# A change to a kernel

A Trainium2 kernel in Tile. Each change is traced through the code before it is run; then its result is given, and at the end why.

## The inputs

From the reference program:

~~~python
D_MODEL = 2048
BATCH = 1
SEQ = 512
DEPTH = 1
CHUNK = 64
D_MIX = D_MODEL
D_HGRN = D_MIX // 2
HGRN_HEAD_DIM = 128
HGRN_HEADS = D_HGRN // HGRN_HEAD_DIM
D_SSM = D_MIX - D_HGRN
SSM_HEAD_DIM = 64
SSM_HEADS = D_SSM // SSM_HEAD_DIM
SSM_GROUPS = 4
SSM_HPG = SSM_HEADS // SSM_GROUPS
SSM_STATE = 128
SSM_CONV = 4
SSM_CONV_DIM = D_SSM + 2 * SSM_GROUPS * SSM_STATE
D_IN_PROJ = 4 * D_HGRN + D_SSM + SSM_CONV_DIM + SSM_HEADS
D_FF = 5632
FFN_CONV = 3
N_MOD = 6
EPS = 1e-6
DT_MIN = 1e-3
DT_MAX = 1e-1
A_MIN = 1.0
A_MAX = 16.0
kernel_name = 'hybrid_hgrn2_ssd_convffn_adaln'
_first_inputs = setup_inputs
_narrow_inputs = setup_inputs
~~~

The reference program's inputs, by name, type and shape:

~~~text
x: float32 [1, 512, 2048]
c: float32 [1, 2048]
w_mod: float32 [1, 2048, 12288]
b_mod: float32 [1, 12288]
norm1_w: float32 [1, 2048]
w_in: float32 [1, 2048, 7184]
hgrn_lb: float32 [2, 1024]
hgrn_gnorm_w: float32 [1, 1024]
ssd_conv_w: float32 [1, 4, 2048]
ssd_conv_b: float32 [1, 2048]
ssd_dt_bias: float32 [1, 16]
ssd_a_log: float32 [1, 16]
ssd_d: float32 [1, 16]
ssd_norm_w: float32 [1, 1024]
w_out: float32 [1, 2048, 2048]
norm2_w: float32 [1, 2048]
ffn_w_up: float32 [1, 2048, 11264]
ffn_conv_w: float32 [1, 3, 11264]
ffn_conv_b: float32 [1, 11264]
ffn_w_down: float32 [1, 5632, 2048]
final_norm_w: float32 [2048]
~~~

## The kernel

This version passes the check below. Parts that the changes do not touch are left out, as marked.

~~~python
from contextlib import ExitStack
import concourse.bass as bass
from concourse import mybir
from concourse._compat import with_exitstack
from concourse.masks import make_identity
F32 = mybir.dt.float32
F32R = mybir.dt.float32r
I8 = mybir.dt.int8
AF = mybir.ActivationFunctionType
ALU = mybir.AluOpType
PSUM = bass.MemoryType.PSUM
P = 128
S = 512
NT = S // P
D = 2048
KT = D // P
DH = 1024
HEADS = 8
GROUPS = 4
HPG = 4
HD = 64
DFF = 5632
NF = DFF // P
EPS = 1e-6
C_Q, C_F, C_V, C_G, C_Z, C_X, C_B, C_C, C_DT = 0, 1024, 2048, 3072, 4096, 5120, 6144, 6656, 7168
SEGMENTS = ((0, 0, 2), (1, 0, 2), (2, 0, 4), (1, 2, 6), (0, 2, 8), (2, 4, 10), (1, 6, 12), (None, 0, 16),
            (2, 10, 16), (0, 8, 16), (1, 12, 16))
LEVELS = (1, 2, 4, 8, 16, 32, 64)
# ... lines 29 to 35 left out
):
# ... lines 37 to 40 left out
    cst = ctx.enter_context(tc.tile_pool(name="cst", bufs=1))
    big = ctx.enter_context(tc.tile_pool(name="big", bufs=15))
    wst = ctx.enter_context(tc.tile_pool(name="wst", bufs=5))
    modp = ctx.enter_context(tc.tile_pool(name="modp", bufs=2))
    tmp = ctx.enter_context(tc.tile_pool(name="tmp", bufs=9))
    sml = ctx.enter_context(tc.tile_pool(name="sml", bufs=3))
    psa = ctx.enter_context(tc.tile_pool(name="psa", bufs=6, space=PSUM))
    psm = ctx.enter_context(tc.tile_pool(name="psm", bufs=2, space=PSUM))
    uid = [0]
    def nm(s):
        uid[0] += 1
        return f"{s}_{uid[0]}"
    def E(dtype=F32, name="e", tag="e"):
        return big.tile([P, 2048], dtype, tag=tag, name=nm(name), bufs={"e": 13, "y": 2, "a": 2}[tag])
    def T(name="t", dtype=F32):
        return tmp.tile([P, 512], dtype, tag="t", name=nm(name))
    wide = [0]
    def ACC(name="acc"):
        if wide[0]:
            wide[0] += 1
            if wide[0] % 8 in (0, 1):
                return MIS(name)
        return psa.tile([P, 512], F32, tag="acc", name=nm(name))
    def MIS(name="mis"):
        return psm.tile([P, 512], F32, tag="mis", name=nm(name))
    def SM(cols, name="s"):
        return sml.tile([P, cols], F32, tag=f"s{cols}", name=nm(name))
    def CT(shape, name, dtype=F32):
        return cst.tile(shape, dtype, tag=name, name=name)
    V, A, G, PE = nc.vector, nc.scalar, nc.gpsimd, nc.tensor
    def bc(ap, shape):
        return ap.unsqueeze(len(ap.shape)).broadcast_to(shape)
    ident = CT([P, P], "ident")
    make_identity(nc, ident)
    ones = CT([P, P], "ones")
    V.memset(ones, 1.0)
    tri = CT([P, P], "tri")
    G.affine_select(out=tri, in_=ones, pattern=[[1, P]], base=0, channel_multiplier=-1,
                    compare_op=ALU.is_ge, fill=0.0)
    tri64 = CT([P, P], "tri64")
    V.tensor_copy(out=tri64, in_=tri)
    V.memset(tri64[0:64, 64:128], 0.0)
    suf = CT([P, P], "suf")
    G.affine_select(out=suf, in_=ones, pattern=[[-1, P]], base=-1, channel_multiplier=1,
                    compare_op=ALU.is_ge, fill=0.0)
    l1m = CT([P, P], "l1m")
    V.memset(l1m, 0.0)
    V.tensor_copy(out=l1m[0:64, 0:64], in_=suf[0:64, 0:64])
    V.tensor_scalar(out=l1m[64:128, 64:128], in0=tri[64:128, 64:128], scalar1=-1.0, scalar2=None, op0=ALU.mult)
    expo = CT([P, 32], "expo")
    V.memset(expo, -0.5)
    def vec_rows(parts, name, q=nc.gpsimd):
        rows = T(name + "r")
        r = 0
        for ap, k in parts:
            q.dma_start(out=rows[r:r + k, 0:P], in_=ap)
            r += k
        return rows, r, name
    def vec_t(rows, n, name):
        ps = MIS()
        PE.transpose(out=ps[:, 0:n], in_=rows[0:n, 0:P], identity=ident[0:n, 0:n])
        t = CT([P, n], name)
        V.tensor_copy(out=t, in_=ps[:, 0:n])
        return t
    def r1(ap):
        return ap.rearrange("o (r p) -> (o r) p", p=P)
    def r2(ap):
        return ap.rearrange("o w (r p) -> (o w r) p", p=P)
    rows_c = vec_rows([(r1(c), KT)], "cT", nc.sync)
    cT = vec_t(*rows_c)
    csig = SM(KT)
    A.activation(out=csig, in_=cT, func=AF.Sigmoid)
    V.tensor_tensor(out=cT, in0=cT, in1=csig, op=ALU.mult)
    def wchunk(dram, k0, nk, pieces):
        raw = wst.tile([P, 2, 512], F32, tag="raw", name=nm("raw"))
        hi = wst.tile([P, 2, 512], F32R, tag="hi", name=nm("whi"), bufs=2)
        lo = wst.tile([P, 2, 512], F32R, tag="lo", name=nm("wlo"), bufs=2)
        o = w = 0
        parts = []
        for c0, n in pieces:
# ... lines 121 to 123 left out
            if n < P:
                shp = [P, nk, HD // n, n]
                parts.append((hi[:, 0:nk, o:o + HD].rearrange("p k (r n) -> p k r n", n=n),
                              hi[:, 0:nk, o + HD:o + P].rearrange("p k (r n) -> p k r n", n=n),
                              raw[:, 0:nk, o:o + n].unsqueeze(2).broadcast_to(shp)))
            else:
                w = o + n
            o += n
        if w:
            parts.insert(0, (hi[:, 0:nk, 0:w], lo[:, 0:nk, 0:w], raw[:, 0:nk, 0:w]))
        with tc.high_priority(offset=600):
            for h_, l_, r_ in parts:
                A.copy(out=h_, in_=r_)
                V.tensor_tensor(out=l_, in0=r_, in1=h_.bitcast(F32), op=ALU.subtract)
        return hi, lo
    def mm3(ps, lh, ll, rh, rl, first, last):
        PE.matmul(out=ps, lhsT=lh, rhs=rh, start=first, stop=False)
        PE.matmul(out=ps, lhsT=lh, rhs=rl, start=False, stop=False)
        PE.matmul(out=ps, lhsT=ll, rhs=rh, start=False, stop=last)
    modT = CT([P, 80], "modT")
    MCOL = {0: 0, 1: 16, 3: 32, 4: 48, 2: 64}
    def mod_unit(part, j4):
        acc = modp.tile([P, 512], F32, tag="macc", name=nm("macc"))
        c0 = part * D + j4 * 512
        last = None
        for q in range(9):
            if q < 8:
                m = wst.tile([P, 2, 512], F32, tag="raw", name=nm("m"))
                nc.sync.dma_start(out=m, in_=wmod[q * 256:(q + 1) * 256, c0:c0 + 512].rearrange(
                    "(k p) n -> p k n", p=P))
            for k in range(2 if q else 0):
                kt = 2 * q - 2 + k
                if kt == 0:
                    V.tensor_scalar(out=acc, in0=last[:, k, :], scalar1=cT[:, kt:kt + 1], scalar2=None, op0=ALU.mult)
                else:
                    V.scalar_tensor_tensor(out=acc, in0=last[:, k, :], scalar=cT[:, kt:kt + 1], in1=acc,
                                           op0=ALU.mult, op1=ALU.add)
            last = m
            if q < 8:
                yield
        ps = MIS()
        if part == 5:
            PE.matmul(out=ps, lhsT=ones, rhs=acc, start=True, stop=True)
            g = gates[part][:, j4 * 512:(j4 + 1) * 512]
            V.tensor_tensor(out=g, in0=g, in1=ps, op=ALU.add)
        else:
            for i in range(4):
                PE.matmul(out=ps[:, i:i + 1], lhsT=acc[:, i * P:(i + 1) * P], rhs=ones[:, 0:1], start=True, stop=True)
            k = 4 * j4
            o = MCOL[part] + k
            V.tensor_tensor(out=modT[:, o:o + 4], in0=ps[:, 0:4], in1=bT[:, part * 16 + k:part * 16 + k + 4],
                            op=ALU.add)
            if part == 4:
                V.scalar_tensor_tensor(out=modT[:, o:o + 4], in0=modT[:, o:o + 4], scalar=1.0, in1=n2T[:, k:k + 4],
                                       op0=ALU.add, op1=ALU.mult)
        yield
    bg = []
    rate, credit = [0], [0]
    def tick(n=None):
        credit[0] += rate[0] if n is None else n
        while credit[0] >= 1:
            credit[0] -= 1
            while bg:
                if next(bg[0], "end") == "end":
                    bg.pop(0)
                else:
                    break
    def mod_pair(j2):
        acc = modp.tile([P, 512], F32, tag="macc", name=nm("macc"))
        for q in range(8):
            m = wst.tile([P, 2, 512], F32, tag="raw", name=nm("m"))
# ... lines 195 to 206 left out
        with tc.high_priority(offset=3000 if j2 else 0):
# ... lines 208 to 218 left out
    def gate_tile(part):
        g = E(name="gate", tag="a")
        nc.scalar.dma_start(out=g, in_=b_mod[0, part * D:(part + 1) * D].partition_broadcast(P))
        gates[part] = g
    def rstd_of(ssq, n, width):
        ms = SM(n, "ms")
        V.tensor_scalar(out=ms, in0=ssq, scalar1=1.0 / width, scalar2=EPS, op0=ALU.mult, op1=ALU.add)
        r = SM(n, "rstd")
        G.tensor_tensor(out=r, in0=ms, in1=expo[:, 0:n], op=ALU.pow)
        return r
    def rstd_bcast(rs):
        ps = MIS()
        for t in range(NT):
            PE.matmul(out=ps[:, t * P:(t + 1) * P], lhsT=rs[:, t:t + 1].broadcast_to([P, P]), rhs=ident,
                      start=True, stop=True)
        return ps
    def transposed_one(src, dst, k0, t, evac, ps, n=4):
        for j in range(n):
            PE.transpose(out=ps[:, j * P:(j + 1) * P], in_=src[:, (k0 + j) * P:(k0 + j + 1) * P], identity=ident)
        o = dst.rearrange("p (j s) -> p j s", j=4)[:, k0 % 4:k0 % 4 + n, t * P:(t + 1) * P]
        i = ps[:, 0:n * P].rearrange("p (j s) -> p j s", j=n)
        if evac % 2:
            A.copy(out=o, in_=i)
        else:
            V.tensor_copy(out=o, in_=i)
    def modulate(src, kt, rb, a, sh, hi, lo):
        t = T("hm")
        V.scalar_tensor_tensor(out=t, in0=src, scalar=a, in1=rb, op0=ALU.mult, op1=ALU.mult)
        A.activation(out=hi, in_=t, func=AF.Identity, bias=sh)
        V.scalar_tensor_tensor(out=lo, in0=t, scalar=sh, in1=hi.bitcast(F32), op0=ALU.add, op1=ALU.subtract)
    xs_ = [E(name="x") for _ in range(NT)]
    xT = [E(name="xT", tag="a" if q == 3 else "e") for q in range(4)]
    def x_load(t):
        nc.sync.dma_start(out=xs_[t], in_=xd[t * P:(t + 1) * P, :])
    xr = {}
    def x_rstd(t):
        ssq = SM(1, "ssq")
        A.activation(out=xbc[t].rearrange("p b s -> p (b s)"), in_=xs_[t], func=AF.Square, accum_out=ssq)
        ms = SM(1, "ms")
        xr[t] = r = SM(1, "rstd")
        A.activation(out=ms, in_=ssq, func=AF.Copy, scale=1.0 / D, bias=EPS)
        G.tensor_tensor(out=r, in0=ms, in1=expo[:, 0:1], op=ALU.pow)
    def x_norm(t):
        A.activation(out=xs_[t], in_=xs_[t], func=AF.Copy, scale=xr[t])
        for q in range(4):
            transposed_one(xs_[t], xT[q], 4 * q, t, q < 3, ACC())
# ... lines 265 to 267 left out
    def h_slot(kt):
        q, j = divmod(kt, 4)
        if j == 0:
            htiles[q] = (E(F32R, "hhi"), E(F32R, "hlo"))
        hi, lo = htiles[q]
        hhi[kt], hlo[kt] = hi[:, j * 512:(j + 1) * 512], lo[:, j * 512:(j + 1) * 512]
    def make_h1(kt):
        h_slot(kt)
        src = xT[kt // 4][:, (kt % 4) * 512:(kt % 4 + 1) * 512]
        t = T("hm")
        A.activation(out=t, in_=src, func=AF.Identity, scale=modT[:, 16 + kt:17 + kt], bias=modT[:, kt:kt + 1])
        A.copy(out=hhi[kt], in_=t)
        V.tensor_tensor(out=hlo[kt], in0=t, in1=hhi[kt].bitcast(F32), op=ALU.subtract)
    def make_h2(kt, src, rb):
        h_slot(kt)
        modulate(src, kt, rb, modT[:, 48 + kt:49 + kt], modT[:, 32 + kt:33 + kt], hhi[kt], hlo[kt])
    ytile = []
    def yv(t):
        return ytile[t // 2].rearrange("p (t f) -> p t f", t=2)[:, t % 2, :]
    xbc = {}
    def ssd_block(ps, g, which):
        ch = {0: 2 * g, 1: 2 * g + 1, 2: 8 + g, 3: 12 + g}[which]
        y = T("cy")
        A.activation(out=y, in_=ps, func=AF.Identity, scale=cwT[:, 48 + ch:49 + ch], bias=cbT[:, ch:ch + 1])
        for k in (1, 2, 3):
            V.scalar_tensor_tensor(out=y[:, k:], in0=ps[:, :S - k], scalar=cwT[:, (3 - k) * 16 + ch:(3 - k) * 16 + ch + 1],
                                   in1=y[:, k:], op0=ALU.mult, op1=ALU.add)
        A.activation(out=xbc[g][:, which, :], in_=y, func=AF.Silu)
    drm = ctx.enter_context(tc.tile_pool(name="drm", bufs=1, space=bass.MemoryType.DRAM))
    acrow = drm.tile([64, P], F32, tag="acrow", name="acrow")
# ... lines 298 to 300 left out
    e3 = CT([P, 3, 64], "e3")
    def ssd_dt(src):
        pt = MIS()
        for t in range(NT):
            PE.transpose(out=pt[:, t * P:(t + 1) * P], in_=src[:, t * P:(t + 1) * P], identity=ident)
        xb, e, z, z2, p = (T(s_)[:, 0:64] for s_ in ("xb", "en", "zz", "z2", "pp"))
        def c4(t_):
            return t_.rearrange("p (c h) -> p c h", c=4)
        V.tensor_tensor(out=c4(xb), in0=c4(pt)[:, :, 0:16], in1=dtb.unsqueeze(1).broadcast_to([P, 4, 16]), op=ALU.add)
        V.tensor_tensor(out=c4(xb), in0=c4(pt)[:, :, 64:80], in1=c4(xb), op=ALU.add)
        V.scalar_tensor_tensor(out=e, in0=xb, scalar=-1.0, in1=xb, op0=ALU.mult, op1=ALU.min)
        A.activation(out=e, in_=e, func=AF.Exp)
        V.tensor_scalar(out=z, in0=e, scalar1=2.0, scalar2=None, op0=ALU.add)
        V.reciprocal(out=z, in_=z)
        V.tensor_tensor(out=z, in0=z, in1=e, op=ALU.mult)
        V.tensor_tensor(out=z2, in0=z, in1=z, op=ALU.mult)
        V.tensor_scalar(out=p, in0=z2, scalar1=1.0 / 19, scalar2=None, op0=ALU.mult)
        for k in (17, 15, 13, 11, 9, 7, 5, 3):
            V.scalar_tensor_tensor(out=p, in0=p, scalar=1.0 / k, in1=z2, op0=ALU.add, op1=ALU.mult)
        V.scalar_tensor_tensor(out=p, in0=p, scalar=1.0, in1=z, op0=ALU.add, op1=ALU.mult)
        V.tensor_scalar(out=xb, in0=xb, scalar1=0.0, scalar2=None, op0=ALU.max)
        V.scalar_tensor_tensor(out=dtt, in0=p, scalar=2.0, in1=xb, op0=ALU.mult, op1=ALU.add)
        V.tensor_tensor(out=c4(dta), in0=c4(dtt), in1=an.unsqueeze(1).broadcast_to([P, 4, 16]), op=ALU.mult)
        pc = MIS()
        for i, m in enumerate((tri, suf, ones, tri64, l1m)):
            PE.matmul(out=pc[:, i * 64:(i + 1) * 64], lhsT=m, rhs=dta, start=True, stop=True)
        A.activation(out=e3.rearrange("p a b -> p (a b)"), in_=pc[:, 0:192], func=AF.Exp)
        V.tensor_scalar(out=negb[:, :, :, 0].rearrange("p h c -> p c h"),
                        in0=pc[:, 192:256].rearrange("p (c h) -> p c h", h=16),
                        scalar1=-1.0, scalar2=None, op0=ALU.mult)
        V.tensor_copy(out=negb[:, :, :, 1].rearrange("p h c -> p c h"),
                      in_=pc[:, 256:320].rearrange("p (c h) -> p c h", h=16))
        pr = MIS()
        PE.matmul(out=pr[0:64, 0:P], lhsT=dta, rhs=tri64, start=True, stop=True)
        ar = T("acr")
        V.tensor_copy(out=ar[0:64, 0:P], in_=pr[0:64, 0:P])
        nc.gpsimd.dma_start(out=acrow, in_=ar[0:64, 0:P])
    def ssd_mix(g):
# ... lines 339 to 342 left out
        dt3 = dtt.rearrange("p (c h) -> p c h", h=16)
        hs = slice(4 * g, 4 * g + 4)
        if not ytile:
            ytile.extend([E(name="y", tag="y"), E(name="y", tag="y")])
# ... lines 347 to 349 left out
        def ycols(cp):
            return ytile[cp].rearrange("p (t f) -> p t f", t=2)[:, :, g * 256:(g + 1) * 256]
        def h4(ap):
            return ap.rearrange("p c (h f) -> p c h f", h=4)
        ps = MIS()
        for t in range(NT):
            PE.matmul(out=ps[:, t * P:(t + 1) * P], lhsT=xb[:, 2, t * P:(t + 1) * P],
                      rhs=xb[:, 3, t * P:(t + 1) * P], start=True, stop=True)
            yield 0
        cbm = T("cbm")
        V.tensor_tensor(out=cbm.rearrange("p (c t) -> p c t", c=4), in0=ps.rearrange("p (c t) -> p c t", c=4),
                        in1=tri.unsqueeze(1).broadcast_to([P, 4, P]), op=ALU.mult)
        mt = {}
        def decay(h):
            hh = 4 * g + h
            m = mt[h] = T("mm")
            nc.gpsimd.dma_start(out=m.rearrange("p (c t) -> p c t", c=4),
                                in_=acrow.rearrange("(c h) t -> h c t", h=16)[hh].partition_broadcast(P))
            m8 = m.rearrange("p (a t) -> p a t", a=8)
            V.tensor_tensor(out=m8, in0=m8, in1=bc(negb[:, hh, :, :].rearrange("p c b -> p (c b)"), [P, 8, 64]),
                            op=ALU.add)
            V.tensor_scalar(out=m, in0=m, scalar1=0.0, scalar2=None, op0=ALU.min)
            A.activation(out=m, in_=m, func=AF.Exp)
            V.tensor_tensor(out=m, in0=m, in1=cbm, op=ALU.mult)
        decay(0)
        for cp in range(2):
            ps = MIS()
            for cc in range(2):
                for b in range(2):
                    t = 2 * cp + cc
                    PE.transpose(out=ps[:, cc * 256 + b * P:cc * 256 + (b + 1) * P], in_=xb[:, b, t * P:(t + 1) * P],
                                 identity=ident)
                    yield 0
            xv = ps.rearrange("p (c h f) -> p c h f", c=2, h=4)
            shp = [P, 2, 4, HD]
            c2 = slice(2 * cp, 2 * cp + 2)
            V.tensor_tensor(out=h4(xdt[:, c2, :]), in0=xv, in1=bc(dt3[:, c2, hs], shp), op=ALU.mult)
            V.tensor_tensor(out=h4(ycols(cp)), in0=xv,
                            in1=bc(dskip[:, hs].unsqueeze(1).broadcast_to([P, 2, 4]), shp), op=ALU.mult)
            V.tensor_tensor(out=h4(xdec[:, c2, :]), in0=h4(xdt[:, c2, :]), in1=bc(dec[:, c2, hs], shp), op=ALU.mult)
        bt = xb[:, 2, :].rearrange("p (c n) -> p c n", c=4)
        ps = MIS()
        for t in range(NT):
            PE.transpose(out=ps[:, t * P:(t + 1) * P], in_=xb[:, 2, t * P:(t + 1) * P], identity=ident)
            yield 0
        A.copy(out=bt, in_=ps.rearrange("p (c f) -> p c f", c=4))
        yield 3
        hst = []
        pst = None
        for cch in range(3):
            if cch % 2 == 0:
                pst = MIS()
            pc = pst[:, (cch % 2) * 256:(cch % 2 + 1) * 256]
            PE.matmul(out=pc, lhsT=bt[:, cch, :], rhs=xdec[:, cch, :], start=True, stop=True)
            yield 0
            hn = xb[:, cch // 2, (cch % 2) * 256:(cch % 2 + 1) * 256]
            if cch == 0:
                V.tensor_copy(out=hn, in_=pc)
            else:
                V.tensor_tensor(out=hn.rearrange("p (h f) -> p h f", h=4), in0=hst[-1].rearrange("p (h f) -> p h f", h=4),
                                in1=bc(cdb[:, cch, hs], [P, 4, HD]), op=ALU.mult)
                V.tensor_tensor(out=hn, in0=hn, in1=pc, op=ALU.add)
            hst.append(hn)
        for h in range(4):
            if h < 3:
                decay(h + 1)
            ps = MIS()
            for cch in range(4):
                PE.matmul(out=ps[:, cch * HD:(cch + 1) * HD], lhsT=mt[h][:, cch * P:(cch + 1) * P],
                          rhs=xdt[:, cch, h * HD:(h + 1) * HD], start=True, stop=True)
                yield 0
            for cp in range(2):
                yh = ycols(cp)[:, :, h * HD:(h + 1) * HD]
                V.tensor_tensor(out=yh, in0=yh, in1=ps[:, cp * 128:(cp + 1) * 128].rearrange("p (t f) -> p t f", t=2),
                                op=ALU.add)
            if h < 3:
                ps = MIS()
                cch = h + 1
                PE.matmul(out=ps[:, 0:256], lhsT=xb[:, 3, cch * P:(cch + 1) * P], rhs=hst[h], start=True, stop=True)
                t = T("yo")[:, 0:256]
                V.tensor_tensor(out=t.rearrange("p (h f) -> p h f", h=4),
                                in0=ps[:, 0:256].rearrange("p (h f) -> p h f", h=4),
                                in1=bc(eac[:, cch, hs], [P, 4, HD]), op=ALU.mult)
                yo = yv(cch)[:, g * 256:(g + 1) * 256]
                V.tensor_tensor(out=yo, in0=yo, in1=t, op=ALU.add)
                yield 0
    otile = []
    vtiles = {}
    orstd = CT([P, 8, 4], "orstd")
    def ov(t):
        return otile[t // 2].rearrange("p (t f) -> p t f", t=2)[:, t % 2, :]
    def hgrn_f(ps, h, f, k):
        A.activation(out=f, in_=ps, func=AF.Sigmoid)
        V.tensor_scalar(out=f, in0=f, scalar1=omlT[:, h:h + 1], scalar2=lbT[:, h:h + 1], op0=ALU.mult, op1=ALU.add)
        A.activation(out=k, in_=ps, func=AF.Sigmoid, scale=-1.0)
        V.tensor_scalar(out=k, in0=k, scalar1=omlT[:, h:h + 1], scalar2=None, op0=ALU.mult)
    def hgrn_q(ps):
        q = T("q")
        A.activation(out=q, in_=ps, func=AF.Sigmoid)
        V.tensor_tensor(out=q, in0=q, in1=ps, op=ALU.mult)
        return q
    def hgrn_mix(h, f, k, q):
        vt = vtiles[h // 4].rearrange("p (c n) -> p c n", c=4)[:, :, (h % 4) * P:(h % 4 + 1) * P]
        ps = MIS()
        for cch in range(4):
            sl = slice(cch * P, (cch + 1) * P)
            PE.matmul(out=ps[:, sl], lhsT=k[:, sl], rhs=q[:, sl], start=True, stop=True)
            yield 0
        att = T("att")
        V.tensor_tensor(out=att.rearrange("p (c t) -> p c t", c=4), in0=ps.rearrange("p (c t) -> p c t", c=4),
                        in1=ident.unsqueeze(1).broadcast_to([P, 4, P]), op=ALU.mult)
        V.tensor_tensor(out=q, in0=q, in1=f, op=ALU.mult)
        yield 2
        tcur = f
        for lv in LEVELS:
            nb = S // (2 * lv)
            ps = MIS()
            npc = P // (2 * lv)
            qv = q.rearrange("p (b two j) -> p b two j", two=2, j=lv)
            kv = k.rearrange("p (b two j) -> p b two j", two=2, j=lv)
            for cch in range(4):
                PE.matmul(out=ps[:, cch * 64:(cch + 1) * 64], lhsT=k[:, cch * P:(cch + 1) * P],
                          rhs=qv[:, cch * npc:(cch + 1) * npc, 1, :], start=True, stop=True)
                if cch < 3:
                    yield 0
            tv = tcur.rearrange("p (b two) -> p b two", two=2)
            V.tensor_tensor(out=qv[:, :, 1, :], in0=qv[:, :, 1, :], in1=bc(tv[:, :, 0], [P, nb, lv]), op=ALU.mult)
            V.tensor_tensor(out=kv[:, :, 0, :], in0=kv[:, :, 0, :], in1=bc(tv[:, :, 1], [P, nb, lv]), op=ALU.mult)
            av = att.rearrange("p (b two j) -> p b two j", two=2, j=lv)[:, :, 1, :]
            V.copy_predicated(out=av, mask=lmask[lv].rearrange("p (b j) -> p b j", j=lv),
                              data=ps[:, 0:256].rearrange("p (b j) -> p b j", j=lv))
            V.tensor_tensor(out=tv[:, :, 0], in0=tv[:, :, 0], in1=tv[:, :, 1], op=ALU.mult)
            tcur = tv[:, :, 0]
            yield 2
        kt_ = T("Kt")[:, 0:3 * P]
        ps = MIS()
        for cch in range(3):
            PE.transpose(out=ps[:, cch * P:(cch + 1) * P], in_=k[:, cch * P:(cch + 1) * P], identity=ident)
            yield 0
        A.copy(out=kt_, in_=ps[:, 0:3 * P])
        yield 1
        ps = MIS()
        for cch in range(3):
            sl = slice(cch * P, (cch + 1) * P)
            PE.matmul(out=ps[:, sl], lhsT=kt_[:, sl], rhs=vt[:, cch, :], start=True, stop=True)
            yield 0
        st = T("st")
        V.tensor_copy(out=st[:, 0:P], in_=ps[:, 0:P])
        for cch in (1, 2):
            V.scalar_tensor_tensor(out=st[:, cch * P:(cch + 1) * P], in0=st[:, (cch - 1) * P:cch * P],
                                   scalar=tcur[:, cch:cch + 1], in1=ps[:, cch * P:(cch + 1) * P],
                                   op0=ALU.mult, op1=ALU.add)
        po = MIS()
        for cch in range(4):
            sl = slice(cch * P, (cch + 1) * P)
            PE.matmul(out=po[:, sl], lhsT=att[:, sl], rhs=vt[:, cch, :], start=True, stop=(cch == 0))
            yield 0
            if cch > 0:
                PE.matmul(out=po[:, sl], lhsT=q[:, sl], rhs=st[:, (cch - 1) * P:cch * P], start=False, stop=True)
                yield 0
        if not otile:
            otile.extend([E(name="o"), E(name="o")])
        for cp in range(2):
            A.copy(out=otile[cp].rearrange("p (t f) -> p t f", t=2)[:, :, h * P:(h + 1) * P],
                   in_=po[:, cp * 256:(cp + 1) * 256].rearrange("p (t f) -> p t f", t=2))
        sq = SM(4, "osq")
        for cch in range(4):
            junk = SM(P, "junk")
            A.activation(out=junk, in_=ov(cch)[:, h * P:(h + 1) * P], func=AF.Square, accum_out=sq[:, cch:cch + 1])
        r = rstd_of(sq, 4, P)
        V.tensor_copy(out=orstd[:, h, :], in_=r)
    active, waiting = [], []
    def small(n=1):
        for g_ in active:
            g_[1] -= 1
        for _ in range(n):
            while len(active) < 2 and waiting:
                active.append([waiting.pop(0), 0])
            for g_ in active:
                if g_[1] <= 0:
                    active.remove(g_)
                    w = next(g_[0], None)
                    if w is not None:
                        g_[1] = w
                        active.append(g_)
                    break
    def drain():
        while active or waiting:
            small()
    def feat_group(pieces, blocks, chunk_src=win, kts=range(0, KT, 2), accs=None, span=(0, KT),
                   rhs=None, kk_in=False):
        accs = accs or [ACC() for _ in blocks]
        rh, rl = rhs or (hhi, hlo)
        for k0 in kts:
            hi, lo = wchunk(chunk_src, k0, 2, pieces)
            tick()
            nb = len(blocks)
            for it in range(2 * nb):
                kk, b = (it % 2, it // 2) if kk_in else divmod(it, nb)
                kt = k0 + kk
                a_, b_ = accs[b], blocks[b]
                lh, ll = hi[:, kk, b_], lo[:, kk, b_]
                if pieces[0][1] < P:
                    PE.matmul(out=a_, lhsT=lh, rhs=rh[kt], start=kt == span[0], stop=False)
                    PE.matmul(out=a_, lhsT=lh, rhs=rl[kt], start=False, stop=kt == span[1] - 1)
                else:
                    mm3(a_, lh, ll, rh[kt], rl[kt], kt == span[0], kt == span[1] - 1)
                small()
        return accs
    def tok_group(dram, c0, lhi, llo, order, w=512, before=None, kk_in=False):
        accs = [ACC()[:, 0:w] for _ in range(NT)]
        n = len(order)
        for i in range(0, n, 2):
            if before:
                before(order[i])
            hi, lo = wchunk(dram, order[i], 2, [(c0, w)])
            tick()
            for it in range(2 * NT):
                kk, t = (it % 2, it // 2) if kk_in else divmod(it, NT)
                kt = order[i] + kk
                ts = slice(t * P, (t + 1) * P)
                mm3(accs[t], lhi[kt][:, ts], llo[kt][:, ts], hi[:, kk, 0:w], lo[:, kk, 0:w],
                    i + kk == 0, i + kk == n - 1)
                small()
        return accs
    def bl(i):
        return slice(i * P, (i + 1) * P)
    lmask = {}
    def level_masks():
        one8 = tmp.tile([P, 256], I8, tag="t", name="one8")
        V.memset(one8, 1)
        for h in LEVELS:
            nb = P // (2 * h)
            m = CT([P, 256], f"lm{h}", I8)
            G.affine_select(out=m, in_=one8, pattern=[[0, 4], [-2 * h, nb], [0, h]], base=0,
                            channel_multiplier=1, compare_op=ALU.is_ge, fill=0.0)
            G.affine_select(out=m, in_=m, pattern=[[0, 4], [2 * h, nb], [0, h]], base=h - 1,
                            channel_multiplier=-1, compare_op=ALU.is_ge, fill=0.0)
            lmask[h] = m
    sets = {
        0: [([(C_X, 256), (C_B, P), (C_C, P)], [(0, 0), (0, 1), (0, 2), (0, 3)]),
            ([(C_X + 256, 256)], [(1, 0), (1, 1)])],
        1: [([(C_X + 512, 256), (C_B + 2 * P, P), (C_C + 2 * P, P)], [(2, 0), (2, 1), (2, 2), (2, 3)]),
            ([(C_B + P, P), (C_C + P, P)], [(1, 2), (1, 3)])],
        2: [([(C_X + 768, 256), (C_B + 3 * P, P), (C_C + 3 * P, P)], [(3, 0), (3, 1), (3, 2), (3, 3)]),
            ([(C_DT, 16)], [None])],
    }
    for g in range(4):
        xbc[g] = E(name="xbc").rearrange("p (b s) -> p b s", b=4)
    dtraw = T("dtraw")
    steps = [(p, q) for p in range(8) for q in range(9)]
    gens = [mod_pair(p) for p in range(8)]
    def advance(p, q=8):
        while steps and steps[0] <= (p, q):
            next(gens[steps.pop(0)[0]], None)
    for t in range(NT):
        x_load(t)
    rows_1 = vec_rows([(r1(b_mod), 96), (r1(norm1_w), 16), (r1(norm2_w), 16)], "p1", nc.sync)
    for t in range(NT):
        x_rstd(t)
        x_norm(t)
        advance(0, 2 * t + 1)
    p1 = vec_t(*rows_1)
    bT, n1T, n2T = p1[:, 0:96], p1[:, 96:112], p1[:, 112:128]
    advance(0, 8)
    rows_2 = vec_rows([(r1(hgrn_gnorm_w), 8), (r1(ssd_norm_w), 8), (r2(ssd_conv_w), 64), (r1(ssd_conv_b), 16),
                       (hgrn_lb.rearrange("l (r p) -> (l r) p", p=P), 16)], "p2")
    level_masks()
    seen = set()
    n_piece = 0
    def v_group(grp):
        accs = tok_group(win, C_V + 512 * grp, hhi, hlo, list(range(KT)), before=lambda kt: advance(*divmod(9 + 2 * kt + 45, 9)) if not grp else None)
        vt = E(name="v")
        vtiles[grp] = vt
        for t in range(NT):
            A.copy(out=vt[:, t * 512:(t + 1) * 512], in_=accs[t])
    for st, k0, k1 in SEGMENTS:
        if k0 == 2 and st == 1:
            p2 = vec_t(*rows_2)
            gnT, snT, cwT, cbT = p2[:, 0:8], p2[:, 8:16], p2[:, 16:80], p2[:, 80:96]
            lb0, lb1 = p2[:, 96:104], p2[:, 104:112]
            lmx = SM(8)
            V.tensor_tensor(out=lmx, in0=lb0, in1=lb1, op=ALU.max)
            lbT, omlT = CT([P, 8], "lbT"), CT([P, 8], "omlT")
            le0, le1 = SM(8), SM(8)
            V.tensor_tensor(out=le0, in0=lb0, in1=lmx, op=ALU.subtract)
            V.tensor_tensor(out=le1, in0=lb1, in1=lmx, op=ALU.subtract)
            A.activation(out=le0, in_=le0, func=AF.Exp)
            A.activation(out=le1, in_=le1, func=AF.Exp)
            V.tensor_tensor(out=le1, in0=le1, in1=le0, op=ALU.add)
            V.reciprocal(out=le1, in_=le1)
            V.tensor_tensor(out=lbT, in0=le0, in1=le1, op=ALU.mult)
            V.tensor_scalar(out=omlT, in0=lbT, scalar1=-1.0, scalar2=1.0, op0=ALU.mult, op1=ALU.add)
            rows_h = T("ph")[:, 0:48]
            for i, ap in enumerate((ssd_dt_bias, ssd_a_log, ssd_d)):
                nc.gpsimd.dma_start(out=rows_h[:, 16 * i:16 * i + 16], in_=ap[0].partition_broadcast(P))
            dtb, an, dskip = (CT([P, 16], s_) for s_ in ("dtb", "an", "dskip"))
            V.tensor_copy(out=dtb, in_=rows_h[:, 0:16])
            V.tensor_copy(out=dskip, in_=rows_h[:, 32:48])
            A.activation(out=an, in_=rows_h[:, 16:32], func=AF.Exp)
            V.tensor_scalar(out=an, in0=an, scalar1=-1.0, scalar2=None, op0=ALU.mult)
        if st is None:
            v_group(0)
            continue
        accs = [[ACC() for _ in b] for _, b in sets[st]]
        for ka in range(k0, k1, 2):
            advance(ka // 2)
            for (pieces, blocks), ac in zip(sets[st], accs):
                feat_group(pieces, [bl(i) for i in range(len(blocks))], kts=[ka], accs=ac, span=(k0, k1))
            n_piece += 1
            tgt = n_piece * 7 // 2
            advance(*divmod(9 + tgt, 9))
        for (_, blocks), ac in zip(sets[st], accs):
            for b_, a_ in zip(blocks, ac):
                src, d_ = (a_, dtraw) if b_ is None else (a_, xbc[b_[0]][:, b_[1], :])
                if st not in seen:
                    A.copy(out=d_, in_=src)
                else:
                    V.tensor_tensor(out=d_, in0=d_, in1=src, op=ALU.add)
                if k1 == KT and b_ is not None:
                    ssd_block(d_, *b_)
        if k1 == KT and st == 2:
            ssd_dt(dtraw)
        seen.add(st)
    for g in (0, 3, 2, 1):
        waiting.append(ssd_mix(g))
    v_group(1)
    bg.extend(mod_unit(4, j) for j in range(4))
    for pr in range(4):
        h0 = 2 * pr
        rate[0] = 0.5
        accs = feat_group([(C_F + P * h0, 256), (C_Q + P * h0, 256)], [bl(i) for i in range(4)])
        fkt = E(name="FK", tag="a").rearrange("p (a s) -> p a s", a=4)
        for i in range(2):
            f_, k_ = fkt[:, 2 * i, :], fkt[:, 2 * i + 1, :]
            hgrn_f(accs[i], h0 + i, f_, k_)
            waiting.append(hgrn_mix(h0 + i, f_, k_, hgrn_q(accs[2 + i])))
    bg.extend([mod_unit(2, j) for j in range(4)] + [mod_unit(3, j) for j in range(4)])
    rate[0] = 1.5
    for j in range(2):
        accs = tok_group(win, C_Z + 512 * j, hhi, hlo, list(range(KT)))
        ysq = SM(8, "ysq")
        for t in range(NT):
            sg = T("zs")
            A.activation(out=sg, in_=accs[t], func=AF.Silu)
            yo = yv(t)[:, j * 512:(j + 1) * 512]
            V.tensor_tensor(out=yo, in0=yo, in1=sg, op=ALU.mult)
            for i in range(2):
                A.activation(out=sg[:, 0:256], in_=yo[:, i * 256:(i + 1) * 256], func=AF.Square,
                             accum_out=ysq[:, 2 * t + i:2 * t + i + 1])
        r = rstd_of(ysq, 8, 256)
        for t in range(NT):
            yo = yv(t)[:, j * 512:(j + 1) * 512]
            for i in range(2):
# ... lines 704 to 707 left out
    def make_mix(kt):
        q, j = divmod(kt, 4)
        if q not in mt_:
            mt_[q] = (E(F32R, "mhi"), E(F32R, "mlo"))
        hi, lo = mt_[q][0][:, j * 512:(j + 1) * 512], mt_[q][1][:, j * 512:(j + 1) * 512]
        mhi[kt], mlo[kt] = hi, lo
        src, col, w = (ov, kt, gnT[:, kt:kt + 1]) if kt < 8 else (yv, kt - 8, snT[:, kt - 8:kt - 7])
        ps = MIS()
        for t in range(NT):
            PE.transpose(out=ps[:, t * P:(t + 1) * P], in_=src(t)[:, col * P:(col + 1) * P], identity=ident)
        A.activation(out=hi, in_=ps, func=AF.Copy, scale=w)
        V.scalar_tensor_tensor(out=lo, in0=ps, scalar=w, in1=hi.bitcast(F32), op0=ALU.mult, op1=ALU.subtract)
    for j in range(2):
        accs = tok_group(win, C_G + 512 * j, hhi, hlo, list(range(KT)))
        if j:
            drain()
        for kt in range(8 + 4 * j, 12 + 4 * j):
            make_mix(kt)
        for t in range(NT):
            sg = T("gs")
            A.activation(out=sg, in_=accs[t], func=AF.Silu)
            for i in range(4):
                h = 4 * j + i
                o = ov(t)[:, h * P:(h + 1) * P]
                V.scalar_tensor_tensor(out=o, in0=o, scalar=orstd[:, h, t:t + 1], in1=sg[:, i * P:(i + 1) * P],
                                       op0=ALU.mult, op1=ALU.mult)
    order = list(range(8, 16)) + list(range(0, 8))
    for kt in range(8):
        make_mix(kt)
    x1 = []
    for t in range(NT):
        x1t = E(name="x1")
        nc.sync.dma_start(out=x1t, in_=xd[t * P:(t + 1) * P, :])
        x1.append(x1t)
    x1T = []
    for q in range(4):
        x1T.append(E(name="x1T", tag=("y", "y", "a", "e")[q]))
    ssq2 = E(name="ssq2", tag="a")[:, 0:512]
    def x1f(kt):
        return x1T[kt // 4][:, (kt % 4) * 512:(kt % 4 + 1) * 512]
    def turn_x(kt):
        ps = MIS()
        for t in range(NT):
            PE.transpose(out=ps[:, t * P:(t + 1) * P], in_=x1[t][:, kt * P:(kt + 1) * P], identity=ident)
            yield 0
        A.copy(out=x1f(kt), in_=ps)
    def turn_x1(q, t, bank):
        ps = bank()
        for j in range(4):
            PE.transpose(out=ps[:, j * P:(j + 1) * P], in_=x1f(4 * q + j)[:, t * P:(t + 1) * P], identity=ident)
            yield 0
        A.copy(out=x1[t][:, q * 512:(q + 1) * 512], in_=ps)
    waiting.extend(turn_x(kt) for kt in range(KT))
    for n in range(4):
        accs = feat_group([(512 * n, 512)], [bl(i) for i in range(4)], chunk_src=wout, kts=order[::2], span=(8, 8),
                          rhs=(mhi, mlo), kk_in=True)
        with tc.high_priority(offset=2000 if n == 3 else 0):
            for i in range(4):
                kt = 4 * n + i
                V.scalar_tensor_tensor(out=x1f(kt), in0=accs[i], scalar=modT[:, 64 + kt:65 + kt], in1=x1f(kt),
                                       op0=ALU.mult, op1=ALU.add)
                if kt == 0:
                    A.activation(out=ssq2, in_=x1f(kt), func=AF.Square)
                else:
                    sq = T("sq")
                    A.activation(out=sq, in_=x1f(kt), func=AF.Square)
                    V.tensor_tensor(out=ssq2, in0=ssq2, in1=sq, op=ALU.add)
        if n == 0:
            waiting.extend(turn_x1(0, t, MIS) for t in range(NT))
        if n == 2:
            drain()
    tick(99)
    with tc.high_priority(offset=2000):
        ps = MIS()
        for t in range(NT):
            PE.matmul(out=ps[:, t:t + 1], lhsT=ssq2[:, t * P:(t + 1) * P], rhs=ones[:, 0:1], start=True, stop=True)
        ssqs = SM(4, "ssq")
        V.tensor_copy(out=ssqs, in_=ps[:, 0:4])
        rb = rstd_bcast(rstd_of(ssqs, 4, D))
    for q in range(1, 4):
        for t in range(NT):
            for _ in turn_x1(q, t, ACC):
                pass
    for kt in range(KT):
        make_h2(kt, x1T[kt // 4][:, (kt % 4) * 512:(kt % 4 + 1) * 512], rb)
    fcw = CT([P, 3 * 2 * NF], "fcw")
    fcb = CT([P, 2 * NF], "fcb")
    fw = r2(ffn_conv_w)
    for i in range(3):
        rows = T("fr")
        nc.scalar.dma_start(out=rows[0:2 * NF, 0:P], in_=fw[i * 2 * NF:(i + 1) * 2 * NF, :])
        ps = MIS()
        PE.transpose(out=ps[:, 0:2 * NF], in_=rows[0:2 * NF, 0:P], identity=ident[0:2 * NF, 0:2 * NF])
        V.tensor_copy(out=fcw[:, i * 2 * NF:(i + 1) * 2 * NF], in_=ps[:, 0:2 * NF])
    rows = T("fr")
    nc.scalar.dma_start(out=rows[0:2 * NF, 0:P], in_=r1(ffn_conv_b))
    ps = MIS()
    PE.transpose(out=ps[:, 0:2 * NF], in_=rows[0:2 * NF, 0:P], identity=ident[0:2 * NF, 0:2 * NF])
    V.tensor_copy(out=fcb, in_=ps[:, 0:2 * NF])
# ... lines 807 to 811 left out
    def conv3(ps, ch):
        y = T("fy")
        A.activation(out=y, in_=ps, func=AF.Identity, scale=fcw[:, 4 * NF + ch:4 * NF + ch + 1], bias=fcb[:, ch:ch + 1])
        V.scalar_tensor_tensor(out=y[:, 1:], in0=ps[:, :S - 1], scalar=fcw[:, 2 * NF + ch:2 * NF + ch + 1], in1=y[:, 1:],
                               op0=ALU.mult, op1=ALU.add)
        V.scalar_tensor_tensor(out=y[:, 2:], in0=ps[:, :S - 2], scalar=fcw[:, ch:ch + 1], in1=y[:, 2:],
                               op0=ALU.mult, op1=ALU.add)
        return y
    def up(u):
        f0 = 2 * u
        accs = feat_group([(f0 * P, 256), (DFF + f0 * P, 256)], [bl(0), bl(2), bl(1), bl(3)], chunk_src=wup, kk_in=True)
# ... lines 823 to 832 left out
    def down(p):
        for q in range(4):
            accs = tok_group(wdn, q * 512, ahi, alo, list(range(4 * p, 4 * p + 4)), kk_in=True)
            cs = slice(q * 512, (q + 1) * 512)
            for t in range(NT):
                m = T("g2")
                V.tensor_tensor(out=m, in0=accs[t], in1=gates[5][:, cs], op=ALU.mult)
                V.tensor_tensor(out=x1[t][:, cs], in0=x1[t][:, cs], in1=m, op=ALU.add)
    def down_last(p):
        whi, wlo = [], []
        for q in range(4):
            whi.append(E(F32R, "dhi").rearrange("p (k n) -> p k n", k=4))
            wlo.append(E(F32R, "dlo").rearrange("p (k n) -> p k n", k=4))
            for h in range(2):
                raw = wst.tile([P, 2, 512], F32, tag="raw", name=nm("raw"))
# ... lines 848 to 884 left out
    NP = NF // 4
# ... lines 886 to 896 left out
_INS = ['x', 'c', 'w_mod', 'b_mod', 'norm1_w', 'w_in', 'hgrn_lb', 'hgrn_gnorm_w', 'ssd_conv_w', 'ssd_conv_b',
        'ssd_dt_bias', 'ssd_a_log', 'ssd_d', 'ssd_norm_w', 'w_out', 'norm2_w', 'ffn_w_up', 'ffn_conv_w',
        'ffn_conv_b', 'ffn_w_down', 'final_norm_w']
_OUTS = [((1, 512, 2048), 'float32')]
def kernel(**inputs):
# ... lines 902 to 907 left out
    for name in _INS:
        a = _np.ascontiguousarray(inputs[name])
        arrays[f"in_{name}_dram"] = a
        args.append(nc.dram_tensor(f"in_{name}_dram", a.shape, mybir.dt.from_np(a.dtype), kind="ExternalInput").ap())
    for i, (shape, dtype) in enumerate(_OUTS):
        import numpy as np
        args.append(nc.dram_tensor(f"out_{i}_dram", shape, mybir.dt.from_np(np.dtype(dtype)), kind="ExternalOutput").ap())
# ... lines 915 to 919 left out
~~~

## The check

Each version is built for the chip and then run in the instruction-level simulator with its race detector on. The run must end, and the outputs must be finite and agree with the reference within bounds. A version can fail by a data race, a semaphore race, a deadlock, NaN or inf, wrong values, a read of memory that it has not written, or a refusal by the build. The simulator fills memory that was never written with NaN and refuses most reads of bytes that still belong to an earlier tile. Tile gives a tile its slot at its first write; tiles of one tag take their slots in the order in which the code first writes them, while other ready work may be reordered; a deadlock over slots is found when the kernel is built. The race detector takes semaphore waits and drains, with what follows from them, as order. Queue order serves between TensorE's matmuls and transposes, except in the row-tile case below; on another engine it does not order a compute instruction's write after an earlier compute instruction's read, whatever the distance. It also counts as data races, when nothing orders them, two engines on one PSUM bank and 32-partition quadrant, reads included; two matmuls from different row tiles of one tiling mode into one bank and quadrant; and two Pool instructions in which different Q7 cores both read or both write the same 16 partitions, the cores being counted from each operand's start partition. A wait on an engine's compute instruction covers its earlier compute instructions. Most reads of SBUF or PSUM bytes last written under another tensor's name are refused, padding included.

## Change 1, to the kernel above

~~~diff
--- before.py
+++ after.py
@@ -72,6 +72,8 @@
         return ap.unsqueeze(len(ap.shape)).broadcast_to(shape)
     ident = CT([P, P], "ident")
     make_identity(nc, ident)
+    flip = CT([P, P], "flip")
+    V.tensor_copy(out=flip, in_=ident[:, ::-1])
     ones = CT([P, P], "ones")
     V.memset(ones, 1.0)
     tri = CT([P, P], "tri")
@@ -438,15 +440,31 @@
     orstd = CT([P, 8, 4], "orstd")
     def ov(t):
         return otile[t // 2].rearrange("p (t f) -> p t f", t=2)[:, t % 2, :]
+    def slot(cch):
+        return slice((cch % 2 * 2 + cch // 2) * P, (cch % 2 * 2 + cch // 2 + 1) * P)
+    def in_slots(dst, src):
+        d = dst.rearrange("p (e c s) -> p e c s", e=2, c=2)
+        i = src.rearrange("p (c e s) -> p c e s", e=2, c=2)
+        return ((d[:, 0, :, :], i[:, :, 0, :]), (d[:, 1, :, ::-1], i[:, :, 1, :]))
+    def halves(t, lv, second, inner=None, base=0, pairs=2):
+        a = t[:, 0:S]
+        es = S // 2 - lv if second else S // 2 + lv
+        inner = [1, lv] if inner is None else inner
+        dims = [list(a.ap[0]), [es, 2], [2 * lv, pairs * P // (2 * lv)]] + [inner]
+        return bass.AP(tensor=a.tensor, offset=a.offset + base + (lv if second else 0), ap=dims)
     def hgrn_f(ps, h, f, k):
-        A.activation(out=f, in_=ps, func=AF.Sigmoid)
+        for o, i in in_slots(f, ps):
+            A.activation(out=o, in_=i, func=AF.Sigmoid)
         V.tensor_scalar(out=f, in0=f, scalar1=omlT[:, h:h + 1], scalar2=lbT[:, h:h + 1], op0=ALU.mult, op1=ALU.add)
-        A.activation(out=k, in_=ps, func=AF.Sigmoid, scale=-1.0)
+        for o, i in in_slots(k, ps):
+            A.activation(out=o, in_=i, func=AF.Sigmoid, scale=-1.0)
         V.tensor_scalar(out=k, in0=k, scalar1=omlT[:, h:h + 1], scalar2=None, op0=ALU.mult)
     def hgrn_q(ps):
         q = T("q")
-        A.activation(out=q, in_=ps, func=AF.Sigmoid)
-        V.tensor_tensor(out=q, in0=q, in1=ps, op=ALU.mult)
+        for o, i in in_slots(q, ps):
+            A.activation(out=o, in_=i, func=AF.Sigmoid)
+        for o, i in in_slots(q, ps):
+            V.tensor_tensor(out=o, in0=o, in1=i, op=ALU.mult)
         return q
     def hgrn_mix(h, f, k, q):
         vt = vtiles[h // 4].rearrange("p (c n) -> p c n", c=4)[:, :, (h % 4) * P:(h % 4 + 1) * P]
@@ -460,31 +478,28 @@
                         in1=ident.unsqueeze(1).broadcast_to([P, 4, P]), op=ALU.mult)
         V.tensor_tensor(out=q, in0=q, in1=f, op=ALU.mult)
         yield 2
-        tcur = f
         for lv in LEVELS:
-            nb = S // (2 * lv)
+            kk = T("kk")[:, 0:256]
+            A.copy(out=kk.rearrange("p (b e j) -> p e b j", e=2, j=lv), in_=halves(k, lv, False))
             ps = MIS()
-            npc = P // (2 * lv)
-            qv = q.rearrange("p (b two j) -> p b two j", two=2, j=lv)
-            kv = k.rearrange("p (b two j) -> p b two j", two=2, j=lv)
-            for cch in range(4):
-                PE.matmul(out=ps[:, cch * 64:(cch + 1) * 64], lhsT=k[:, cch * P:(cch + 1) * P],
-                          rhs=qv[:, cch * npc:(cch + 1) * npc, 1, :], start=True, stop=True)
-                if cch < 3:
+            for pr in range(2):
+                o = ps[:, 0:256].rearrange("p (e c b j) -> p e c b j", e=2, c=2, j=lv)[:, :, pr, :, :]
+                PE.matmul(out=o, lhsT=kk[:, pr * P:(pr + 1) * P], rhs=halves(q, lv, True, base=pr * P, pairs=1),
+                          start=True, stop=True)
+                if pr == 0:
                     yield 0
-            tv = tcur.rearrange("p (b two) -> p b two", two=2)
-            V.tensor_tensor(out=qv[:, :, 1, :], in0=qv[:, :, 1, :], in1=bc(tv[:, :, 0], [P, nb, lv]), op=ALU.mult)
-            V.tensor_tensor(out=kv[:, :, 0, :], in0=kv[:, :, 0, :], in1=bc(tv[:, :, 1], [P, nb, lv]), op=ALU.mult)
-            av = att.rearrange("p (b two j) -> p b two j", two=2, j=lv)[:, :, 1, :]
-            V.copy_predicated(out=av, mask=lmask[lv].rearrange("p (b j) -> p b j", j=lv),
-                              data=ps[:, 0:256].rearrange("p (b j) -> p b j", j=lv))
-            V.tensor_tensor(out=tv[:, :, 0], in0=tv[:, :, 0], in1=tv[:, :, 1], op=ALU.mult)
-            tcur = tv[:, :, 0]
-            yield 2
+            q2, k1 = halves(q, lv, True), halves(k, lv, False)
+            V.tensor_tensor(out=k1, in0=k1, in1=halves(f, lv, True, inner=[0, lv]), op=ALU.mult)
+            V.tensor_tensor(out=q2, in0=q2, in1=halves(f, lv, False, inner=[0, lv]), op=ALU.mult)
+            V.copy_predicated(out=halves(att, lv, True), mask=lmask[lv].rearrange("p (e b j) -> p e b j", e=2, j=lv),
+                              data=ps[:, 0:256].rearrange("p (e b j) -> p e b j", e=2, j=lv))
+            fb = f.rearrange("p (e b two j) -> p e b two j", e=2, two=2, j=lv)
+            V.tensor_tensor(out=fb[:, :, :, 0, 0], in0=fb[:, :, :, 0, 0], in1=fb[:, :, :, 1, 0], op=ALU.mult)
+            yield 3
         kt_ = T("Kt")[:, 0:3 * P]
         ps = MIS()
         for cch in range(3):
-            PE.transpose(out=ps[:, cch * P:(cch + 1) * P], in_=k[:, cch * P:(cch + 1) * P], identity=ident)
+            PE.transpose(out=ps[:, cch * P:(cch + 1) * P], in_=k[:, slot(cch)], identity=ident)
             yield 0
         A.copy(out=kt_, in_=ps[:, 0:3 * P])
         yield 1
@@ -497,15 +512,22 @@
         V.tensor_copy(out=st[:, 0:P], in_=ps[:, 0:P])
         for cch in (1, 2):
             V.scalar_tensor_tensor(out=st[:, cch * P:(cch + 1) * P], in0=st[:, (cch - 1) * P:cch * P],
-                                   scalar=tcur[:, cch:cch + 1], in1=ps[:, cch * P:(cch + 1) * P],
+                                   scalar=f[:, slot(cch).start:slot(cch).start + 1], in1=ps[:, cch * P:(cch + 1) * P],
                                    op0=ALU.mult, op1=ALU.add)
+        fwd = T("fwd")
+        for n, o in enumerate((att, q)):
+            A.copy(out=fwd[:, n * 256:(n + 1) * 256].rearrange("p (c s) -> p c s", c=2),
+                   in_=o[:, 256:512].rearrange("p (c s) -> p c s", c=2)[:, :, ::-1])
+        def tokens(o, n, cch):
+            return fwd[:, n * 256 + cch // 2 * P:n * 256 + (cch // 2 + 1) * P] if cch % 2 else o[:, slot(cch)]
+        yield 1
         po = MIS()
         for cch in range(4):
             sl = slice(cch * P, (cch + 1) * P)
-            PE.matmul(out=po[:, sl], lhsT=att[:, sl], rhs=vt[:, cch, :], start=True, stop=(cch == 0))
+            PE.matmul(out=po[:, sl], lhsT=tokens(att, 0, cch), rhs=vt[:, cch, :], start=True, stop=(cch == 0))
             yield 0
             if cch > 0:
-                PE.matmul(out=po[:, sl], lhsT=q[:, sl], rhs=st[:, (cch - 1) * P:cch * P], start=False, stop=True)
+                PE.matmul(out=po[:, sl], lhsT=tokens(q, 1, cch), rhs=st[:, (cch - 1) * P:cch * P], start=False, stop=True)
                 yield 0
         if not otile:
             otile.extend([E(name="o"), E(name="o")])
@@ -581,10 +603,12 @@
         for h in LEVELS:
             nb = P // (2 * h)
             m = CT([P, 256], f"lm{h}", I8)
-            G.affine_select(out=m, in_=one8, pattern=[[0, 4], [-2 * h, nb], [0, h]], base=0,
-                            channel_multiplier=1, compare_op=ALU.is_ge, fill=0.0)
-            G.affine_select(out=m, in_=m, pattern=[[0, 4], [2 * h, nb], [0, h]], base=h - 1,
-                            channel_multiplier=-1, compare_op=ALU.is_ge, fill=0.0)
+            for e in range(2):
+                me = m[:, e * P:(e + 1) * P]
+                G.affine_select(out=me, in_=one8[:, 0:P], pattern=[[0, 2], [-2 * h, nb], [0, h]], base=-e * h,
+                                channel_multiplier=1, compare_op=ALU.is_ge, fill=0.0)
+                G.affine_select(out=me, in_=me, pattern=[[0, 2], [2 * h, nb], [0, h]], base=h - 1 + e * h,
+                                channel_multiplier=-1, compare_op=ALU.is_ge, fill=0.0)
             lmask[h] = m
     sets = {
         0: [([(C_X, 256), (C_B, P), (C_C, P)], [(0, 0), (0, 1), (0, 2), (0, 3)]),
@@ -621,8 +645,15 @@
         accs = tok_group(win, C_V + 512 * grp, hhi, hlo, list(range(KT)), before=lambda kt: advance(*divmod(9 + 2 * kt + 45, 9)) if not grp else None)
         vt = E(name="v")
         vtiles[grp] = vt
-        for t in range(NT):
-            A.copy(out=vt[:, t * 512:(t + 1) * 512], in_=accs[t])
+        for t in (1, 3, 0, 2):
+            if t % 2:
+                vr = T("vr")
+                A.copy(out=vr, in_=accs[t])
+                ps = MIS()
+                PE.matmul(out=ps, lhsT=flip, rhs=vr, start=True, stop=True)
+                A.copy(out=vt[:, t * 512:(t + 1) * 512], in_=ps)
+            else:
+                A.copy(out=vt[:, t * 512:(t + 1) * 512], in_=accs[t])
     for st, k0, k1 in SEGMENTS:
         if k0 == 2 and st == 1:
             p2 = vec_t(*rows_2)
~~~

### Trace

1. The diff by hunks.
- Setup: new constant `flip` [128,128] F32 (tag flip, pool `cst`), copied from `ident[:, ::-1]`.
- Helpers `slot`, `in_slots`, `halves`; `hgrn_f` and `hgrn_q` write f, k, q through `in_slots`.
- Level loop: new T tile `kk`, two matmuls instead of four, custom access patterns, an in-place `fb` product, `yield 3`.
- After the levels: `slot` indices, new T tile `fwd`, one more `yield 1`.
- `level_masks`: two halves per mask.
- `v_group`: odd chunks go through T `vr`, a matmul with `flip` and a MIS bank.

2. Layout. `slot(cch)` gives 0→0, 1→2, 2→1, 3→3 (times 128). `in_slots` puts chunk 2c at `d[:,0,c,:]` and chunk 2c+1 reversed at `d[:,1,c,::-1]`, which agrees. The two writes cover all 512 columns before `tensor_scalar` reads them. A step of -1 in the free dimension is an element step, not a partition step. ScalarE and VectorE write SBUF here.

3. `halves`. With `second`, offset lv and e step 256-lv: e=0 starts at lv, e=1 at 256. Without it: 0 and 256+lv. In a reversed chunk the later half in time is stored first, so both are right. Last element for lv=64, first half, e=1: 320+128+63=511, inside the 512 columns. For lv=1: 257+2·127=511. For `second` the inner extent is 256-lv, equal to the e step, so rows do not overlap. Dim 0 is taken from `a.ap[0]`, so the partition step stays one row.

4. `kk`. Written as `(b e j)`, read as 128 columns per `pr`. Column b·2lv+e·lv+j is e=0 storage position b·2lv+j, and for e=1 b·2lv+lv+j. Row index of the product is therefore the storage position in the chunk, for both parities. All 256 columns are written (2·(256/2lv)·lv=256).

5. Matmuls. `rhs` has 2·(128/2lv)·lv = 128 columns. `o` takes e step 128, chunk pr step 64; the two products fill `ps[:,0:256]`, 1 KiB of one bank. Each has `start=True` on disjoint columns and nothing accumulates, so clearing bits harms no data. Three free dimensions also occur in the printed VectorE operands such as `h4(...)`. For TensorE the Trainium skill mentions a 4-D tensor layout of `step_elem`/`num_elem` pairs, with the partitions counted apart from them, which has room for three.

6. Masks. For e, the first select keeps p-2hb-eh≥0, the second p≤2hb+eh+h-1. With h=64, nb=1: e=0 keeps rows 0..63, e=1 rows 64..127. These are the rows of step 4, and cross terms between parities are dropped. Column order (e, chunk, b, j) matches `ps` and `halves(att, lv, True)`. Both Pool instructions start at partition 0, so each core re-reads only its own partitions.

7. Decays. k1 is scaled by `halves(f, lv, True, inner=[0, lv])`, the product at the start of the later half; q2 by the earlier half. Both read f before `fb[...,0,0]` is multiplied by `fb[...,1,0]`. `kk` and the matmuls precede the updates in code, so tracked dependencies keep the old values. After lv=64 the chunk product sits at `slot(cch).start`, which the state scalar reads. Values agree with the removed `tcur`.

8. Do the values meet v in the right order? Odd chunks of `att` and `k` have reversed source rows, and `flip` reverses vt's partitions for t=1,3. `fwd` reverses columns of `att` and `q` for odd chunks: att in 0:256, q in 256:512, indexed `n*256 + cch // 2 * P`. Output rows come back in token order. Nothing else printed reads `vtiles`.

9. Deadlock on tag t (9 slots)? A head holds q, att and kk; at its end q, att, st, fwd. Four queued q plus two heads lacking fwd would close a cycle: 4+2·2+st=9, and the first fwd could never come. So the calls of `small()` have to be counted.
An ssd generator has 39 yields, 40 steps, as printed (lines of it are left out). A pair takes 81 calls, so h0 starts at call 163. A head has 34 yields, 35 steps. Two heads take 10 calls for the first five steps each, five calls per level, and reach st and fwd at step 27, 59 calls in; a pair repeats every 77. Hence h0's step 27 is at 222 and h1 ends at 239; h2's is at 299 and h3 ends at 316; h4 begins at 317.
New q pairs appear at calls 128, 192, 256, 320. At 320 h2 and h3 are finished in code, so four queued q never coincide with heads lacking fwd.

10. The tight spot: at 299–300 live tiles are q2, att2, st2, fwd2, q3, att3, st3, q4, q5, nine, and fwd3 is the tenth. It waits for h2, whose remaining `po` matmuls need no new T tile. At 384 the `zs` tiles wait in the same way for h4. The order is acyclic. In the levels 3+3+2=8 tiles are live.

11. MIS (2 slots): `v_group(1)` takes a bank while two ssd generators hold theirs, near call 64. They stand around h=2, where evacuation is an add into `yh` with no new T tile, so those banks free independently of `vr`. `v_group(0)` runs with no ssd or head generator active. The `ps` that takes the `flip` product is one 512-column bank, legal in size.

12. Space. big 17·8192=139264; wst 36864; modp 4096; tmp 18432; sml about 2016; printed constants with `flip` plus dtt, dta, negb at their apparent sizes about 10432. Sum about 211104 against about 212,800 bytes, leaving about 1.7 KB. Further constants on left-out lines cannot be counted.

13. New names: `flip` is written before `v_group`; `kk`, `fwd` and `vr` are wholly written before being read. PSUM reads by A and V wait through tracked dependencies on matmuls.

14. Weighing: no fault was followed to an end. The riskiest access is the tenth T tile `fwd` beside two queued q; it closes because `po` of the earlier head needs no new T tile. What remains is the builder's handling of `::-1` and hand-built patterns, and the space margin. The forecast is a pass.

Verdict before the run: it passes the check (chance of passing: 73 in 100).

### Result

The version deadlocked.

~~~text
DeadlockException: Deadlock detected!
Tile v_484_2887 (needed by I-2898, InstTensorCopy from kernel.py::656) is waiting for a slot of tag 'e' of pool 'big' (bufs=13); all of that tag's slots are held by hhi_142_781, hhi_209_1163, hhi_281_1597, hhi_57_317, hlo_143_782, hlo_210_1164, hlo_282_1598, hlo_58_318, v_315_1844, xbc_12_127, xbc_13_128, xbc_14_129, xbc_15_130.
Tile mis_496_2936 (needed by I-2937, InstMatmult from kernel.py::430) is waiting for a slot of tag 'mis' of pool 'psm' (bufs=2); all of that tag's slots are held by mis_486_2890, mis_488_2895.
Tile acc_553_3335 (needed by I-3346, InstMatmult from kernel.py::142) is waiting for a slot of tag 'acc' of pool 'psa' (bufs=6); all of that tag's slots are held by acc_416_2460, acc_418_2462, acc_489_2900, acc_490_2901, acc_491_2902, acc_492_2903.
Tile whi_581_3474 (needed by I-3478, InstTensorCopy from kernel.py::138) is waiting for a slot of tag 'hi' of pool 'wst' (bufs=2); all of that tag's slots are held by whi_558_3340, whi_569_3405.
Tile raw_619_3730 (needed by I-3733, InstDMACopy from kernel.py::123) is waiting for a slot of tag 'raw' of pool 'wst' (bufs=5); all of that tag's slots are held by raw_580_3473, raw_587_3524, raw_593_3569, raw_598_3612, raw_608_3673.
If the tiles on a line above must be live at the same time, raise bufs= for their tag or give some of them another tag.
  line 946, in kernel: with _tile.TileContext(nc) as tc:
~~~

## Trying a fix

The message shows a cycle. `v_484`, the `vt` of `v_group(1)`, needs an `e` slot; all 13 hold eight `hhi`/`hlo`, `v_315` and four `xbc`. Only a finished `ssd_mix` frees an `xbc`, yet 64 `small()` calls leave the first two generators short of their 40 steps. Their remaining banks come later; `mis_496` waits behind `mis_486` and `mis_488`, likely the two `flip` products, whose only reader is the copy into `vt`. The change's `ps = MIS()` in `v_group` set this off; the other lines follow. One repair is to let no MIS bank wait for `vt`. Writing the product back into `accs[t]`, already copied to `vr`, does so: those ACC banks waited for `vt` before the change too. Staging in T tiles would tie up tag `t` instead.

~~~diff
--- before.py
+++ after.py
@@ -650,9 +650,6 @@
                 vr = T("vr")
                 A.copy(out=vr, in_=accs[t])
-                ps = MIS()
-                PE.matmul(out=ps, lhsT=flip, rhs=vr, start=True, stop=True)
-                A.copy(out=vt[:, t * 512:(t + 1) * 512], in_=ps)
-            else:
-                A.copy(out=vt[:, t * 512:(t + 1) * 512], in_=accs[t])
+                PE.matmul(out=accs[t], lhsT=flip, rhs=vr, start=True, stop=True)
+            A.copy(out=vt[:, t * 512:(t + 1) * 512], in_=accs[t])
     for st, k0, k1 in SEGMENTS:
         if k0 == 2 and st == 1:
~~~

With no MIS bank tied to `vt`, the first `ssd_mix` can finish and free its `xbc`. `vr` is released by the product alone. The product overwrites a bank only after the tracked copy has read it, and `start=True` replaces the old sum. No space is added. Four ACC banks wait for `vt`, as in the passing kernel. The risk is what the early stop hid: the tenth `t` tile at `fwd`, and the hand-built and reversed patterns in the level loop. Chance of passing: 77 in 100.

The patched version passed the check.

The run confirms that the cycle is gone and that nothing behind it fails the check; the patched version was not run on a chip. The patch cures the fault for the check and keeps both flips. It gives up the early release of the two odd ACC banks, which now wait for `vt`. "Only a finished `ssd_mix` frees an `xbc`" is too strict: its last printed read is `lhsT=xb[:, 3, ...]` at h=2, in the 35th step.

## Why change 1 failed

The rule comes from the check's text: tiles of one tag are first written in code order, so a bank asked for later cannot go ahead of earlier ones and has to wait while these hold all of the tag's slots, and such a wait, if it closes a cycle, is found when the kernel is built. Before the change, `v_group` copied its accumulators straight into `vt`. While that copy waited it held only `acc` banks, which the `ssd_mix` generators never ask for in their printed lines.

On a chip. The build stops while the instructions are being ordered, so no program exists and nothing reaches a chip.

The trace in hindsight. Step 11 went wrong. It came to the right place and moment, "`v_group(1)` takes a bank while two ssd generators hold theirs, near call 64", but asked only whether the older banks free "independently of `vr`". It did not ask what the new flip banks wait for. It also spoke of one bank where the loop takes two, as many as `bufs=2` of `psm`. Step 14 then named the wrong risks: `fwd` on tag t, the builder's handling of the patterns and the space margin, none of which stopped the patched version.

No step counted the live tiles of tag `e`; steps 9 and 10 counted tag t alone, so step 10's "The order is acyclic" covered too little. The printed code gives the sum: `h_slot` makes four `hhi`/`hlo` pairs, `xbc[g] = E(name="xbc")` four tiles and `v_group(0)` one, together 13 with `"e": 13`. Step 9's own count of 40 steps in an ssd generator, set against 64 calls shared by two of them, leaves each at about 32, before the last printed read of `xbc` in the 35th. So no `xbc` is released in code order when `vt` is made.

Neither run contradicts the counts of steps 9 and 10 for tag t.

To carry over. Where a change puts a short-lived bank between a producer and a tile that may itself wait for a slot, count that tile's tag at the moment of its first write, and check whether the work that would free a slot needs the same banks later in code order.
